# A change to a kernel

A Trainium2 kernel in Tile for eight cores. Each change is traced through the code before it is run; then its result is given, and at the end why.

## The inputs

From the reference program:

~~~python
D_MODEL = 1024
BATCH = 1
SEQ = 256
DEPTH = 1
HGRN_HEADS = 8
HGRN_DK = D_MODEL // HGRN_HEADS
HGRN_DV = D_MODEL // HGRN_HEADS
HGRN_CHUNK = 64
MOBA_HEADS = 8
MOBA_HD = D_MODEL // MOBA_HEADS
MOBA_BLOCK = 256
MOBA_TOPK = 3
MOBA_QCHUNK = 16
ROPE_THETA = 10000.0
D_FF = ((8 * D_MODEL + 3 * 256 - 1) // (3 * 256)) * 256
N_PROJ = 2 * HGRN_HEADS * HGRN_DK + 2 * HGRN_HEADS * HGRN_DV + 3 * MOBA_HEADS * MOBA_HD + 2 * D_MODEL
DN_ALPHA = (2.0 * DEPTH) ** 0.25
DN_BETA = (8.0 * DEPTH) ** -0.25
LN_EPS = 1e-5
RMS_EPS = 1e-6
kernel_name = 'hybrid_hgrn2_moba_deepnorm'
_drawn_inputs = setup_float32
def setup_float32(seed: int = 0) -> dict:
    key = jax.random.key(0)
    ks = jax.random.split(key, 16)
    def nrm(k, shape, scale):
        return jax.random.normal(k, shape, jnp.float32) * scale
    d_a = HGRN_HEADS * HGRN_DV
    d_b = MOBA_HEADS * MOBA_HD
    return {
        'x': nrm(ks[0], (BATCH, SEQ, D_MODEL), 1.0),
        'w_in': nrm(ks[1], (DEPTH, D_MODEL, N_PROJ), D_MODEL ** -0.5),
        'lb_logits': nrm(ks[2], (DEPTH + 1, HGRN_HEADS * HGRN_DK), 0.1),
        'hgrn_norm_w': 1.0 + nrm(ks[3], (DEPTH, d_a), 0.02),
        'w_branch_a': nrm(ks[4], (DEPTH, d_a, D_MODEL), d_a ** -0.5),
        'w_branch_b': nrm(ks[5], (DEPTH, d_b, D_MODEL), d_b ** -0.5),
        'b_gate': nrm(ks[6], (DEPTH, 2 * D_MODEL), 0.1),
        'w_out': nrm(ks[7], (DEPTH, D_MODEL, D_MODEL), D_MODEL ** -0.5 * DN_BETA),
        'ln1_w': 1.0 + nrm(ks[8], (DEPTH, D_MODEL), 0.02),
        'ln1_b': nrm(ks[9], (DEPTH, D_MODEL), 0.02),
        'w_ffn_in': nrm(ks[10], (DEPTH, D_MODEL, 2 * D_FF), D_MODEL ** -0.5),
        'w_ffn_down': nrm(ks[11], (DEPTH, D_FF, D_MODEL), D_FF ** -0.5 * DN_BETA),
        'ln2_w': 1.0 + nrm(ks[12], (DEPTH, D_MODEL), 0.02),
        'ln2_b': nrm(ks[13], (DEPTH, D_MODEL), 0.02),
    }
def setup_float32(seed=0):
    import zlib
    import numpy as np
    out = dict(_drawn_inputs(seed))
    spreads = {}
    factors = {'lb_logits': 8.0,
     'hgrn_norm_w': 24.97,
     'b_gate': 7.994,
     'ln1_w': 2.88,
     'ln1_b': 2.726,
     'ln2_w': 24.012,
     'ln2_b': 22.881,
     'w_branch_b': 3.19}
    for name, (base, spread) in spreads.items():
        noise = np.random.default_rng([zlib.crc32(name.encode()), seed]).standard_normal(out[name].shape)
        drawn = base * np.exp(spread * noise) if base else spread * noise
        out[name] = jnp.asarray(drawn.astype(out[name].dtype))
    for name, factor in factors.items():
        out[name] = (out[name] * factor).astype(out[name].dtype)
    return out
def setup_inputs():
    return {k: jnp.asarray(v).astype(jnp.bfloat16) for k, v in setup_float32(0).items()}
~~~

## The kernel

This version passes the check below.

~~~python
import numpy as np
import ml_dtypes
import concourse.bass as bass
import concourse.tile as tile
from concourse import mybir
from concourse.replica_groups import get_hbm_peer
BF = mybir.dt.bfloat16
F32 = mybir.dt.float32
A = mybir.AluOpType
AF = mybir.ActivationFunctionType
AX8 = ("core_a", "core_b", "hbm")
GROUP = [list(range(8))]
D = 1024
S = 256
NK = 8
FF = 2816
FC = FF // 8
ALPHA = 2.0 ** 0.25
LN_EPS = 1e-5
RMS_EPS = 1e-6
SCALE = 128 ** -0.5
LB_MIN = 5e-5
def input_shard_spec():
    return {
        "lb_logits": (None, AX8),
        "hgrn_norm_w": (None, AX8),
        "w_branch_a": (None, None, AX8),
        "w_branch_b": (None, None, AX8),
        "w_out": (None, None, AX8),
        "w_ffn_down": (None, AX8, None),
    }
def _rope_tables():
    half = 64
    inv = 10000.0 ** (-np.arange(half, dtype=np.float64) / half)
    ang = np.arange(S, dtype=np.float64)[None, :] * inv[:, None]
    c, s = np.cos(ang), np.sin(ang)
    t = np.concatenate([np.concatenate([c, c], 0), np.concatenate([-s, s], 0)], 1) * 128 ** -0.25
    return t.astype(ml_dtypes.bfloat16)
def _block_ones():
    i = np.arange(128) % 16
    return (i[:, None] == i[None, :]).astype(np.float32) / 1024
def kernel(tc: tile.TileContext, ins: dict, outs: list) -> None:
    nc = tc.nc
    V, SC, P, T, SY = nc.vector, nc.scalar, nc.gpsimd, nc.tensor, nc.sync
    out = outs[0]
    rope_d = nc.inline_tensor(_rope_tables(), name="rope_tab")
    bo_d = nc.inline_tensor(_block_ones(), name="blk_ones")
    with tc.sbuf_pool(name="sb", bufs=1) as sb, tc.psum_pool(name="ps", bufs=7) as pp, \
            tc.psum_pool(name="wp", bufs=1) as wpool:
        def tl(shape, dt, name):
            return sb.tile(shape, dt, name=name)
        def ps(name, dt=F32):
            n = 512 if dt == F32 else 1024
            return pp.tile([128, n], dt, name=name, tag="ps")
        xn = tl([128, 2, D], BF, "xn")
        xsrc = ins["x"][0].rearrange("(a p) d -> p a d", p=128)
        vrow = tl([19, 128], BF, "vrow")
        lrow = tl([2, 128], BF, "lrow")
        wz = tl([128, 512], BF, "wz")
        V.memset(wz[:], 0.0)
        rope = tl([128, 2, S], BF, "rope")
        SY.dma_start(out=rope[:], in_=rope_d[:, :].rearrange("p (c t) -> p c t", c=2))
        SY.dma_start(out=lrow[:], in_=ins["lb_logits"][:, :])
        for a in range(2):
            SC.dma_start(out=xn[:, a, :], in_=xsrc[:, a, :])
        pid = SY.partition_id()
        pid_p = P.partition_id()
        wr = ins["w_in"][0].rearrange("(k p) n -> p k n", p=128)
        G_HQ, G_HF, G_HI, G_HG, G_MQ, G_MK, G_MV, G_GA, G_GB = range(9)
        wt = {}
        pair, odd = (pid >> 1).with_bounds(max_val=3), pid & 1
        def load_group(g):
            t = tl([128, NK, 128], BF, f"w{g}")
            SY.dma_start(out=t[:], in_=wr[:, :, bass.ds(pid * 128 + g * 1024, 128)])
            wt[g] = t
        def load_pair(g0, g1):
            t = tl([128, NK, 256], BF, f"w{g0}")
            SY.dma_start(out=t[:], in_=wr[:, :, bass.ds(pair * 256 + odd * ((g1 - g0) * 1024) + g0 * 1024, 256)])
            wt[g0] = t
        def load_rows(r, v):
            SY.dma_start(out=vrow[r:r + v.shape[0], :], in_=v)
        def rows(nm):
            return ins[nm][0].rearrange("(r c) -> r c", c=128)
        load_group(G_HF)
        load_rows(0, rows("ln1_w"))
        load_pair(G_MQ, G_MK)
        load_rows(8, rows("ln1_b"))
        load_group(G_HQ)
        load_pair(G_HI, G_MV)
        load_rows(17, ins["b_gate"][0, bass.ds(pair * 256 + odd * 1024, 256)].rearrange("(a n) -> a n", a=2))
        load_rows(16, ins["hgrn_norm_w"][:, :])
        load_group(G_HG)
        wgate = tl([128, NK, 256], BF, "wgate")
        def load_gate(k0, k1):
            src = wr[:, k0:k1, bass.ds(pair * 256 + odd * 1024 + G_GA * 1024, 256)]
            SY.dma_start(out=wgate[:, k0:k1, :], in_=src)
        load_gate(0, 4)
        wb = {}
        def load_w(nm, gate):
            t = tl([128, NK, 128], BF, nm + "_t")
            if gate:
                gate(t[0:1, 0, 0:1])
            SY.dma_start(out=t[:], in_=ins[nm][0].rearrange("(p k) n -> p k n", k=NK))
            wb[nm] = t
        def v_gate(ap):
            V.memset(ap, 0.0)
        def s_gate(ap):
            SC.activation(ap, wz[0:1, 0:1], AF.Copy)
        wfi = tl([128, NK, 2, FC], BF, "wfi")
        wfd = tl([128, 3, D], BF, "wfd")
        bo = tl([128, 128], F32, "bo")
        lnv = tl([128, 4, 128], BF, "lnv")
        wfsrc = ins["w_ffn_in"][0].rearrange("(k p) n -> p k n", p=128)
        def load_wfi(k, n, eng=V):
            if eng is V:
                V.memset(wfi[0:1, k:k + n, 0, 0:1], 0.0)
            else:
                SC.activation(wfi[0:1, k:k + n, 0, 0:1], wz[0:1, 0:n].unsqueeze(2), AF.Copy)
            for i in range(k, k + n):
                SY.dma_start(out=wfi[:, i], in_=wfsrc[:, i, :].rearrange("p (j f) -> p j f", j=2)
                             [:, :, bass.ds(pid * FC, FC)])
        def load_wfi_half(k, j, gate=None):
            if gate:
                gate(wfi[0:1, k, j, 0:1])
            SY.dma_start(out=wfi[:, k, j, :], in_=wfsrc[:, k, j * FF:(j + 1) * FF][:, bass.ds(pid * FC, FC)])
        for j in range(2):
            load_wfi_half(2, j)
        def load_wfd():
            V.memset(wfd[0:1, 0, 0:1], 0.0)
            SY.dma_start(out=wfd[:, 0:2, :], in_=ins["w_ffn_down"][0, 0:256].rearrange("(k p) n -> p k n", p=128))
            V.memset(wfd[0:1, 2, 0:1], 0.0)
            SY.dma_start(out=wfd[0:96, 2, :], in_=ins["w_ffn_down"][0, 256:352])
        def load_tail():
            V.memset(bo[0:1, 0:1], 0.0)
            SY.dma_start(out=bo[:], in_=bo_d[:, :])
            for i, nm in enumerate(("ln1_w", "ln1_b", "ln2_w", "ln2_b")):
                v = ins[nm][0].rearrange("(j c) -> j c", c=128)
                V.memset(lnv[0:1, i, 0:1], 0.0)
                SY.dma_start(out=lnv[:, i, :], in_=v.unsqueeze(1).broadcast_to([8, 16, 128]))
        ident = tl([128, 128], BF, "ident")
        P.memset(ident[:], 1.0)
        P.affine_select(out=ident[:], in_=ident[:], compare_op=A.is_equal, fill=0.0, base=0,
                        pattern=[[-1, 128]], channel_multiplier=1)
        mneg = tl([128, 128], BF, "mneg")
        P.memset(mneg[:], 0.0)
        P.affine_select(out=mneg[:], in_=mneg[:], compare_op=A.is_ge, fill=-30000.0, base=0,
                        pattern=[[-1, 128]], channel_multiplier=1)
        m01 = tl([128, 128], BF, "m01")
        P.memset(m01[:], 1.0)
        P.affine_select(out=m01[:], in_=m01[:], compare_op=A.is_ge, fill=0.0, base=0,
                        pattern=[[1, 128]], channel_multiplier=-1)
        zrow = wz[0:1, 0:128]
        sel = tl([128, 240], BF, "sel")
        V.memset(sel[:], 0.0)
        V.tensor_copy(sel[:, 112:128], ident[:, 0:16])
        for r in range(1, NK):
            V.tensor_tensor(sel[:, 112:128], sel[:, 112:128], ident[:, 16 * r:16 * (r + 1)], A.add)
        kz, qz = [tl([128, 2, 8, 16], BF, n) for n in ("kz", "qz")]
        V.memset(kz[:, :, 4:8, :], 0.0)
        V.memset(qz[:, :, 0:4, :], 0.0)
        cst = tl([128, 8], F32, "cst")
        P.memset(cst[:, 0:1], 0.0)
        P.memset(cst[:, 1:2], LN_EPS)
        P.memset(cst[:, 2:3], -0.5)
        P.memset(cst[:, 3:4], RMS_EPS)
        P.memset(cst[:, 4:5], float(np.log(0.5)))
        xo = tl([128, 2, 128], BF, "xo")
        P.tensor_copy(xo[:], xn[:, :, bass.ds(pid_p * 128, 128)])
        a_hi = float(ml_dtypes.bfloat16(2 * ALPHA))
        al = [tl([128, 128], BF, f"al{i}") for i in range(2)]
        for t, v in zip(al, (a_hi, 2 * ALPHA - a_hi)):
            P.tensor_scalar(t[:], ident[:], v, None, A.mult)
        eps2 = tl([128, 2], F32, "eps2")
        P.memset(eps2[:], 0.0)
        P.memset(eps2[:, 1:2], LN_EPS * 128)
        H = range(2)
        yaA = [tl([128, NK, 128], BF, f"yaA{h}") for h in H]
        ybA = [tl([128, NK, 128], BF, f"ybA{h}") for h in H]
        gA = [tl([128, NK, 128], BF, f"gA{h}") for h in H]
        rA = [tl([128, NK, 128], BF, f"rA{h}") for h in H]
        stA = [tl([128, 6 * NK + 3], F32, f"stA{h}") for h in H]
        for t in stA:
            P.memset(t[:, 6 * NK:6 * NK + 2], 0.0)
            P.memset(t[:, 6 * NK + 2:6 * NK + 3], 4.0 * D * LN_EPS)
        rO = [tl([128, 128], BF, f"rO{h}") for h in H]
        pA = [tl([128, D], BF, f"pA{h}") for h in H]
        oA = [tl([128, D], BF, f"oA{h}") for h in H]
        QK, HV = [tl([128, 2, S], BF, n) for n in ("QK", "HV")]
        GG = [tl([128, 2, 128], BF, f"GG{h}") for h in H]
        shared = [t[:] for l in ((QK, HV), GG, yaA, ybA, gA, rA, rO, pA, oA) for t in l] + [t[:, 0:6 * NK] for t in stA]
        with tc.collective(replica_groups=GROUP, shared_outs=shared, sems=23) as cc:
            sems = list(cc.sems)
            def bcast(i, dst, src, wait=True, **kw):
                inc = cc.remote_dma_broadcast_einops(dst, src, remote_sem=sems[i], local_sem=sems[20], **kw)
                cc.wait_inc(sems[20], nc.gpsimd.remote_dma_broadcast_local_sem_inc, acquire_for_writing=[src])
                if wait:
                    cc.wait_inc(sems[i], inc, acquire=[dst])
            ET = mybir.EngineType
            def swap(i, dst, src):
                for arm in tc.SwitchCoreId([ET.Pool], n=128):
                    e = arm.logical % 2
                    peer = get_hbm_peer(arm.pa)
                    to = ((0x00ff, 1 - e, peer.peer_routing_id, peer.peer_pid),
                          (0xff00, e, arm.pa.rid, arm.pa.pnc))
                    cc.remote_dma_fused(
                        [bass.RemoteDMATransfer(
                            dma_engine_mask=m, srcs=[bass.Src(src[:, a, :])],
                            dsts=[bass.Dst(dst[:, e, :], rid=rid, pnc=pnc, write_sem=sems[i].sem)])
                            for m, a, rid, pnc in to], local_sem=sems[20])
                    cc.wait_inc(sems[20], 16, acquire_for_writing=[src[:]])
                cc.wait_inc(sems[i], 16, acquire=[dst[:]])
            man = tc.manual_schedule(engines={ET.PE, ET.Activation, ET.DVE, ET.Pool})
            man.__enter__()
            SC.preload_act_table_set("natural_log_exp_and_others")
            wps = wpool.tile([128, 512], F32, name="wps", tag="wp")
            def warm(n):
                for _ in range(n):
                    T.matmul(wps[:, 0:512], wz[:, 0:128], wz[:], start=True, stop=True)
            warm(6)
            xT = tl([128, NK, S], BF, "xT")
            for a in range(2):
                for q in range(2):
                    pt = ps(f"xt{a}{q}", BF)
                    for i in range(4):
                        k = 4 * q + i
                        T.transpose(pt[:, 128 * i:128 * (i + 1)], xn[:, a, 128 * k:128 * (k + 1)], ident[:])
                    dst = xT[:, 4 * q:4 * q + 4, 128 * a:128 * (a + 1)]
                    src = pt[:, 0:512].rearrange("p (k t) -> p k t", k=4)
                    if q == 0:
                        V.tensor_copy(dst, src)
                    else:
                        SC.activation(dst, src, AF.Copy)
            def projT(g, name, a=0):
                p = ps(name)
                for k in range(NK):
                    T.matmul(p[:, 0:S], wt[g][:, k, 128 * a:128 * (a + 1)], xT[:, k, :],
                             start=(k == 0), stop=(k == NK - 1))
                return p
            def projN(g, name, n=128):
                p = ps(name)
                for h in H:
                    for k in range(NK):
                        T.matmul(p[:, n * h:n * (h + 1)], xT[:, k, 128 * h:128 * (h + 1)], wt[g][:, k, :],
                                 start=(k == 0), stop=(k == NK - 1))
                return p
            pl = ps("pl", BF)
            T.transpose(pl[:, 0:2], lrow[:], ident[0:2, 0:2])
            lcol = tl([128, 2], F32, "lcol")
            V.tensor_copy(lcol[:], pl[:, 0:2])
            lt = tl([128, 8], F32, "lt")
            LD, LE, LP, LB, LBF, L1M = [slice(i, i + 1) for i in range(6)]
            V.tensor_tensor(lt[:, LD], lcol[:, 1:2], lcol[:, 0:1], A.subtract)
            V.tensor_scalar(lt[:, LD], lt[:, LD], 40.0, -40.0, A.min, A.max)
            SC.activation(lt[:, LE], lt[:, LD], AF.Exp)
            SC.activation(lt[:, LP], lt[:, LE], AF.Ln, bias=1.0)
            SC.activation(lt[:, LB], lt[:, LP], AF.Exp, scale=-1.0)
            p_hf = projT(G_HF, "p_hf")
            zc = tl([128, S], F32, "zc")
            V.tensor_scalar(zc[:], p_hf[:, 0:S], -40.0, None, A.max)
            V.tensor_scalar(lt[:, LBF], lt[:, LB], LB_MIN, None, A.max)
            V.tensor_tensor(lt[:, L1M], lt[:, LD], lt[:, LP], A.subtract)
            Ez = tl([128, S], F32, "Ez")
            SC.activation(Ez[:], zc[:], AF.Exp, scale=-1.0)
            l2 = tl([128, S], F32, "l2")
            SC.activation(l2[:], Ez[:], AF.Ln, scale=lt[:, LBF], bias=1.0)
            l1 = tl([128, S], F32, "l1")
            SC.activation(l1[:], Ez[:], AF.Ln, bias=1.0)
            SC.preload_act_table_set("exp_and_others")
            warm(3)
            p_qk0 = projT(G_MQ, "p_qk0", 0)
            p_qk = [p_qk0, [ps(f"p_qk1{u}") for u in H]]
            for u in H:
                for k in range(NK):
                    T.matmul(p_qk[1][u][:, 0:128], wt[G_MQ][:, k, 128:256], xT[:, k, 128 * u:128 * (u + 1)],
                             start=(k == 0), stop=(k == NK - 1))
            p_hq = projT(G_HQ, "p_hq")
            qkr = tl([128, 2, S], BF, "qkr")
            sw = tl([128, 2, S], BF, "sw")
            t0, t1 = [tl([128, 2, S], BF, f"qk_{i}") for i in range(2)]
            def qk_src(a, u):
                return (p_qk[0][:, 0:S], slice(0, S)) if a == 0 else \
                    (p_qk[1][u][:, 0:128], slice(128 * u, 128 * (u + 1)))
            def rope_swap(a, u=0):
                p, ts = qk_src(a, u)
                SC.activation(sw[64:128, a, ts], p[0:64], AF.Copy)
                SC.activation(sw[0:64, a, ts], p[64:128], AF.Copy)
            def rope_t0(a, u=0):
                p, ts = qk_src(a, u)
                V.tensor_tensor(t0[:, a, ts], p, rope[:, 0, ts], A.mult)
            def rope_t1(a):
                V.tensor_tensor(t1[:, a, :], sw[:, a, :], rope[:, 1, :], A.mult)
            def rope_add(a):
                V.tensor_tensor(qkr[:, a, :], t0[:, a, :], t1[:, a, :], A.add)
            rope_t0(0)
            G = tl([128, S], F32, "G")
            V.tensor_tensor_scan(G[:], l2[:], l1[:], 0.0, A.add, A.subtract)
            w1 = tl([128, S], F32, "w1")
            P.tensor_tensor(w1[:], zc[:], l1[:], A.add)
            Gv = G[:].rearrange("p (b s) -> p b s", s=16)
            aC = tl([128, S], F32, "aC")
            aCv = aC[:].rearrange("p (b s) -> p b s", s=16)
            rope_t0(1, 0)
            rope_t0(1, 1)
            V.tensor_tensor(aCv, Gv, Gv[:, :, 7:8].broadcast_to([128, 16, 16]), A.subtract)
            Mc = Gv[:, :, 7]
            ca = tl([128, 56], F32, "ca")
            M2 = Mc.rearrange("p (m u) -> p m u", u=2)
            M4 = Mc.rearrange("p (m u) -> p m u", u=4)
            M8 = Mc.rearrange("p (m u) -> p m u", u=8)
            c4 = lambda o: ca[:, o:o + 8].rearrange("p (m u) -> p m u", u=2)
            c8 = lambda o: ca[:, o:o + 8].rearrange("p (m u) -> p m u", u=4)
            kg = tl([128, S], F32, "kg")
            V.tensor_tensor(kg[:], w1[:], aC[:], A.add)
            P.tensor_tensor(ca[:, 0:8], M2[:, :, 1], M2[:, :, 0], A.subtract)
            P.tensor_tensor(c8(32), M8[:, :, 4:8], M8[:, :, 3:4].broadcast_to([128, 2, 4]), A.subtract)
            P.tensor_tensor(ca[:, 40:48], Mc[:, 7:8].broadcast_to([128, 8]), Mc[:, 0:8], A.subtract)
            P.tensor_tensor(ca[:, 48:56], Mc[:, 8:16], Mc[:, 7:8].broadcast_to([128, 8]), A.subtract)
            P.tensor_tensor(c4(8), M4[:, :, 1:2].broadcast_to([128, 4, 2]), M4[:, :, 0:2], A.subtract)
            P.tensor_tensor(c4(16), M4[:, :, 2:4], M4[:, :, 1:2].broadcast_to([128, 4, 2]), A.subtract)
            P.tensor_tensor(c8(24), M8[:, :, 3:4].broadcast_to([128, 2, 4]), M8[:, :, 0:4], A.subtract)
            rope_swap(0)
            rope_swap(1, 0)
            rope_swap(1, 1)
            cf = tl([128, 56], F32, "cf")
            SC.activation(cf[:], ca[:], AF.Exp)
            KC = tl([128, S], BF, "KC")
            SC.activation(KC[:], kg[:], AF.Exp, scale=-1.0, bias=lt[:, L1M])
            tq = tl([128, S], F32, "tq")
            SC.activation(tq[:], p_hq[:, 0:S], AF.Tanh, scale=0.5)
            eC = tl([128, S], BF, "eC")
            SC.activation(eC[:], aC[:], AF.Exp, bias=cst[:, 4:5])
            rope_t1(0)
            rope_add(0)
            rope_t1(1)
            V.memset(wgate[0:1, 4, 0:1], 0.0)
            load_gate(4, 8)
            load_wfi_half(3, 0)
            rope_add(1)
            q1 = tl([128, S], BF, "q1")
            V.scalar_tensor_tensor(q1[:], tq[:], 1.0, p_hq[:, 0:S], A.add, A.mult)
            hvl = tl([128, 2, S], BF, "hvl")
            p_hv = [ps(f"p_hv{h}") for h in H]
            for h in H:
                for k in range(NK):
                    T.matmul(p_hv[h][:, 0:S], xT[:, k, 128 * h:128 * (h + 1)], wt[G_HI][:, k, :],
                             start=(k == 0), stop=(k == NK - 1))
            def hv_copy(h):
                src = p_hv[h][:, 0:S].rearrange("p (a c) -> p a c", a=2)
                SC.activation(hvl[:, :, 128 * h:128 * (h + 1)], src, AF.Copy)
            for h in H:
                hv_copy(h)
            QC = tl([128, S], BF, "QC")
            V.tensor_tensor(QC[:], q1[:], eC[:], A.mult)
            load_wfi_half(3, 1, v_gate)
            KB = tl([128, 8, 2, 16], BF, "KB")
            KC2 = KC[:].rearrange("p (m u s) -> p m u s", u=2, s=16)
            V.tensor_copy(KB[:, :, 1, :], KC2[:, :, 1, :])
            def lvl(src, b, first, off, name, eng=V, t=None):
                n = 128 // b
                u = b // 16
                t = t or tl([128, n, u, 16], BF, name)[:]
                sv = src[:].rearrange("p (m w u s) -> p m w u s", w=2, u=u, s=16)
                eng.tensor_tensor(t, sv[:, :, 0 if first else 1],
                                  cf[:, off:off + n * u].rearrange("p (m u) -> p m u", u=u)
                                  .unsqueeze(3).broadcast_to([128, n, u, 16]), A.mult)
                return t.rearrange("p m u s -> p (m u s)") if b != 64 else None
            swap(17, QK, qkr)
            qr, kr = QK[:, 0, :], QK[:, 1, :]
            lvl(KC, 64, True, 24, "K64", P, kz[:, :, 0:4, :])
            V.tensor_tensor(KB[:, :, 0, :], KC2[:, :, 0, :],
                            cf[:, 0:8].unsqueeze(2).broadcast_to([128, 8, 16]), A.mult)
            K32 = lvl(KC, 32, True, 8, "K32", P)
            Q32 = lvl(QC, 32, False, 16, "Q32")
            lvl(QC, 64, False, 32, "Q64", P, qz[:, :, 4:8, :])
            swap(18, HV, hvl)
            load_w("w_branch_b", s_gate)
            load_w("w_branch_a", s_gate)
            K128 = lvl(KC, 128, True, 40, "K128", P)
            Q128 = lvl(QC, 128, False, 48, "Q128", P)
            KBf = KB[:].rearrange("p m u s -> p m (u s)")
            hv, mv = [HV[:, j, :].rearrange("p (h c) -> p h c", h=2) for j in range(2)]
            def hgrn_scores(h, a_ps=None):
                a_ps = a_ps or ps(f"a{h}")
                ze = [t[:, h].rearrange("p u s -> p (u s)") for t in (kz, qz)]
                T.matmul(a_ps[:, 0:128], wz[:, 0:128], wz[:, 0:128], start=True, stop=False)
                for b in range(2):
                    o = 32 * (2 * h + b)
                    T.matmul(a_ps[64 * b:64 * b + 32, 64 * b + 32:64 * b + 64], K32[:, o:o + 32], Q32[:, o:o + 32],
                             start=False, stop=False)
                for b in range(4):
                    m = 4 * h + b
                    t0 = 128 * h + 32 * b
                    T.matmul(a_ps[32 * b:32 * b + 16, 32 * b:32 * b + 16], KC[:, t0:t0 + 16], QC[:, t0:t0 + 16],
                             start=False, stop=False)
                    T.matmul(a_ps[32 * b:32 * b + 32, 32 * b + 16:32 * b + 32], KBf[:, m, :],
                             QC[:, t0 + 16:t0 + 32], start=False, stop=False)
                T.matmul(a_ps[:, 0:128], *ze, start=False, stop=True)
                return a_ps
            def hgrn_mask(h, a_ps):
                aT = tl([128, 128], BF, f"aT{h}")
                V.tensor_tensor(aT[:], a_ps[:, 0:128], m01[:], A.mult)
                return aT
            def hgrn_eps(h):
                o_ps = ps(f"o{h}")
                V.memset(o_ps[:, 128:129], (RMS_EPS * 128) ** 0.5)
                return o_ps
            def hgrn_mm(h, o_ps, aT, aT2):
                if h:
                    T.matmul(o_ps[:, 0:128], aT2[:], hv[:, 0, :], start=True, stop=False)
                T.matmul(o_ps[:, 0:128], aT[:], hv[:, h, :], start=(h == 0), stop=True)
            def hgrn_sq(h, o_ps):
                st = tl([128, 4], F32, f"rst{h}")
                sq = tl([128, 129], BF, f"rsq{h}")
                SC.activation(sq[:], o_ps[:, 0:129], AF.Square, scale=2 * 128 ** -0.5, accum_out=st[:, 0:1])
                P.tensor_tensor(st[:, 1:2], st[:, 0:1], cst[:, 2:3], A.pow)
                return st
            def diag(col, name):
                t = tl([128, 128], BF, name)
                V.tensor_scalar(t[:], ident[:], col, None, A.mult)
                return t
            def hgrn_u(h, o_ps, hgs):
                u = tl([128, 128], BF, f"u{h}")
                V.tensor_tensor(u[:], o_ps[:, 0:128], hgs[:], A.mult)
                return u
            def hgrn_send(h, u, dg):
                yt = ps(f"yt{h}")
                T.matmul(yt[:, 0:128], u[:], dg[:], start=True, stop=True)
                yT = tl([128, 128], BF, f"yaT{h}")
                V.tensor_scalar(yT[:], yt[:, 0:128], vcol[:, 16:17], None, A.mult)
                bcast(2 * h + 1, yaA[h][:], yT[:], repeat="R (a k) t -> S (R a) k t", sizes=dict(k=8))
            def att_scores(h):
                n = 128 * (h + 1)
                s_ps = ps(f"s{h}")
                T.matmul(s_ps[:, 0:n], qr[:, 128 * h:128 * (h + 1)], kr[:, 0:n], start=True, stop=False)
                T.matmul(s_ps[:, n - 128:n], ident[:], mneg[:], start=False, stop=True)
                return s_ps
            def att_max(h, s_ps):
                sm = tl([128, 4], F32, f"sm{h}")
                V.reduce_max(sm[:, 0:1], s_ps[:, 0:128 * (h + 1)], axis=mybir.AxisListType.X, negate=True)
                return sm
            def att_exp(h, s_ps, sm):
                n = 128 * (h + 1)
                pr = tl([128, n], BF, f"pr{h}")
                SC.activation(pr[:], s_ps[:, 0:n], AF.Exp, bias=sm[:, 0:1], accum_out=sm[:, 2:3])
                return pr, sm
            def att_tr(h, pr, dg, pt=None):
                n = 128 * (h + 1)
                pt = pt or ps(f"pt{h}")
                for j in range(h + 1):
                    T.matmul(pt[:, 128 * j:128 * (j + 1)], pr[:, 128 * j:128 * (j + 1)], dg[:], start=True, stop=True)
                pT = tl([128, n], BF, f"pT{h}")
                V.tensor_copy(pT[:], pt[:, 0:n])
                return pT
            def att_diag(h, sm):
                V.reciprocal(sm[:, 3:4], sm[:, 2:3])
                return diag(sm[:, 3:4], f"dp{h}")
            y_ps = [None, None]
            def att_mm(h, pT):
                y_ps[h] = ps(f"yb{h}")
                for j in range(h + 1):
                    T.matmul(y_ps[h][:, 0:128], mv[:, j, :], pT[:, 128 * j:128 * (j + 1)],
                             start=(j == 0), stop=(j == h))
            def att_send(h):
                yT = tl([128, 128], BF, f"ybT{h}")
                V.tensor_copy(yT[:], y_ps[h][:, 0:128])
                bcast(2 * h, ybA[h][:], yT[:], repeat="R (a k) t -> S (R a) k t", sizes=dict(k=8))
            def merge_mm(h, j):
                w, y = ((wb["w_branch_a"], yaA[h]), (wb["w_branch_b"], ybA[h]))[j]
                z = ps(f"z{j}{h}")
                for k in range(NK):
                    T.matmul(z[:, 0:128], w[:, k, :], y[:, k, :], start=(k == 0), stop=(k == NK - 1))
                return z
            m_ = {}
            def merge_mul(h, j, z):
                m_[h, j] = tl([128, 128], BF, f"m{j}{h}")
                V.scalar_tensor_tensor(m_[h, j][:], GG[h][:, j, :], 1.0, z[:, 0:128], A.add, A.mult)
            def merge_send(h):
                g = tl([128, 128], BF, f"g{h}")
                V.tensor_tensor(g[:], m_[h, 0][:], m_[h, 1][:], A.add)
                bcast(4 + h, gA[h][:], g[:], repeat="R (a k) t -> S (R a) k t", sizes=dict(k=8))
            p_hg = [None, None]
            hgs = [tl([128, 128], F32, f"hgs{h}") for h in H]
            th = [tl([128, 128], F32, f"th{h}") for h in H]
            def hg_mm(h):
                p_hg[h] = ps(f"p_hg{h}")
                for k in range(NK):
                    T.matmul(p_hg[h][:, 0:128], xT[:, k, 128 * h:128 * (h + 1)], wt[G_HG][:, k, :],
                             start=(k == 0), stop=(k == NK - 1))
                SC.activation(th[h][:], p_hg[h][:, 0:128], AF.Tanh, scale=0.5)
                if h == 0:
                    load_wfi_half(7, 0, s_gate)
            def hg_mul(h):
                V.scalar_tensor_tensor(hgs[h][:], th[h][:], 1.0, p_hg[h][:, 0:128], A.add, A.mult)
            p_g = [wps, None]
            vgb = tl([128, 2], F32, "vgb")
            def gate_mm(h, a, k0, k1):
                dst = p_g[h][:, 128 * a:128 * (a + 1)]
                for k in range(k0, k1):
                    T.matmul(dst, wgate[:, k, 128 * a:128 * (a + 1)], xT[:, k, 128 * h:128 * (h + 1)],
                             start=(k == 0), stop=(k == NK - 1))
            ggl = [tl([128, 2, 128], BF, f"ggl{h}") for h in H]
            def gate_send(h):
                for a in range(2):
                    SC.activation(ggl[h][:, a, :], p_g[h][:, 128 * a:128 * (a + 1)], AF.Tanh, scale=0.5,
                                  bias=vgb[:, a:a + 1])
                    if (h, a) == (1, 0):
                        load_wfi(1, 1, SC)
            o0 = hgrn_eps(0)
            s0 = att_scores(0)
            s1 = att_scores(1)
            sm0 = att_max(0, s0)
            e0 = att_exp(0, s0, sm0)
            sm1 = att_max(1, s1)
            e1 = att_exp(1, s1, sm1)
            a0 = hgrn_scores(0)
            hg_mm(0)
            V.reciprocal(e0[1][:, 3:4], e0[1][:, 2:3])
            aT0 = hgrn_mask(0, a0)
            dp0 = diag(e0[1][:, 3:4], "dp0")
            a1 = ps("a1")
            pv = ps("pv", BF)
            hgrn_mm(0, o0, aT0, None)
            pT0 = att_tr(0, e0[0], dp0)
            rsq0 = hgrn_sq(0, o0)
            load_wfi(0, 1, SC)
            hg_mul(0)
            gate_mm(0, 0, 0, 4)
            att_mm(0, pT0)
            att_send(0)
            u0 = hgrn_u(0, o0, hgs[0])
            gate_mm(0, 0, 4, 8)
            T.transpose(pv[:, 0:19], vrow[:], ident[0:19, 0:19])
            vcol = tl([128, 17], F32, "vcol")
            SC.activation(vcol[:, 0:8], pv[:, 0:8], AF.Copy, scale=-1.0)
            SC.activation(vcol[:, 8:17], pv[:, 8:17], AF.Copy)
            SC.activation(vgb[:], pv[:, 17:19], AF.Copy, scale=0.5)
            dg0 = diag(rsq0[:, 1:2], "dg0")
            dp1 = att_diag(1, e1[1])
            o1 = hgrn_eps(1)
            a2 = ps("a2")
            pt1 = ps("pt1")
            gate_mm(0, 1, 0, 4)
            hgrn_send(0, u0, dg0)
            gate_mm(0, 1, 4, 8)
            gate_send(0)
            load_w("w_out", s_gate)
            swap(19, GG[0], ggl[0])
            hgrn_scores(1, a1)
            T.matmul(a2[:, 0:128], K128, Q128, start=True, stop=True)
            aT2 = tl([128, 128], BF, "aT2")
            SC.activation(aT2[:], a2[:, 0:128], AF.Copy)
            aT1 = hgrn_mask(1, a1)
            pT1 = att_tr(1, e1[0], dp1, pt1)
            hg_mm(1)
            hgrn_mm(1, o1, aT1, aT2)
            rsq1 = hgrn_sq(1, o1)
            att_mm(1, pT1)
            att_send(1)
            hg_mul(1)
            load_wfi_half(7, 1, v_gate)
            u1 = hgrn_u(1, o1, hgs[1])
            zb, za = merge_mm(0, 1), merge_mm(0, 0)
            merge_mul(0, 1, zb)
            dg1 = diag(rsq1[:, 1:2], "dg1")
            merge_mul(0, 0, za)
            p_g[1] = wps
            gate_mm(1, 0, 0, 8)
            merge_send(0)
            hgrn_send(1, u1, dg1)
            gate_mm(1, 1, 0, 8)
            gate_send(1)
            SC.preload_act_table_set("silu_and_others")
            swap(16, GG[1], ggl[1])
            wo = wb["w_out"]
            rN = [tl([128, 128], BF, f"rN{h}") for h in H]
            def mix_mm(h):
                rn = ps(f"rn{h}")
                for i in range(2):
                    T.matmul(rn[:, 0:128], al[i][:], xo[:, h, :], start=(i == 0), stop=False)
                for k in range(NK):
                    T.matmul(rn[:, 0:128], gA[h][:, k, :], wo[:, k, :], start=False, stop=(k == NK - 1))
                return rn
            def mix(h, rn):
                st = tl([128, 6], F32, f"pst{h}")
                V.bn_stats(out=st[:], in_=rn[:, 0:128])
                bcast(8 + h, stA[h][:, 0:6 * NK].rearrange("p (r f) -> p r f", f=6), st[:], repeat="R p f -> S p R f")
                V.tensor_scalar(rN[h][:], rn[:, 0:128], -1.0, None, A.mult)
                bcast(6 + h, rA[h][:], rN[h][:], repeat="R p c -> S p R c")
            def ln1_stats(h):
                o = tl([128, 3], F32, f"ln1{h}")
                V.bn_aggr(out=o[:, 0:2], in_=stA[h][:])
                P.tensor_tensor(o[:, 2:3], o[:, 1:2], cst[:, 2:3], A.pow)
                return o[:, 0:1], o[:, 2:3]
            def center(eng, dst, src, o):
                eng.tensor_scalar(dst, src, *o, A.add, A.mult)
            xh = [tl([128, 128], BF, f"xh{h}") for h in H]
            def send_own(h):
                bcast(10, rO[h][:], xh[h][:], rearrange="R (S p) c -> S (R p) c", wait=False)
                if h:
                    cc.wait_inc(sems[10], 32, acquire=[t[:] for t in rO])
            def ffn_mm(h, x, k0, k1, hp=None, js=range(2)):
                hp = hp or [ps(f"h{j}{h}") for j in range(2)]
                for i in range(k0, k1):
                    k = KO[h][i]
                    for j in js:
                        T.matmul(hp[j][:, 0:FC], x[:, k, :], wfi[:, k, j, :], start=(i == 0), stop=(i == NK - 1))
                return hp
            KO = ((0, 1, 2, 3, 7, 4, 5, 6), (0, 1, 7, 6, 2, 3, 4, 5))
            def ffn_act(h, hp):
                s = tl([128, FC], BF, f"fs{h}")
                SC.activation(s[:], hp[0][:, 0:FC], AF.Silu)
                act = tl([128, FC], BF, f"act{h}")
                V.tensor_tensor(act[:], hp[1][:, 0:FC], s[:], A.mult)
                return act
            def ffn_tr(h, act, dve=False):
                at = ps(f"at{h}", BF)
                T.transpose(at[:, 0:128], act[:, 0:128], ident[:])
                T.transpose(at[:, 128:256], act[:, 128:256], ident[:])
                T.transpose(at[0:96, 256:384], act[:, 256:352], ident[:])
                aT = tl([128, 3, 128], BF, f"actT{h}")
                V.tensor_copy(aT[:, 0:2, :], at[:, 0:256].rearrange("p (f t) -> p f t", f=2))
                if dve:
                    V.tensor_copy(aT[0:96, 2, :], at[0:96, 256:384])
                else:
                    SC.activation(aT[0:96, 2, :], at[0:96, 256:384], AF.Copy)
                return aT
            def ffn_down(aT, dps, c0, f0=0, f1=3):
                w = 512 // len(dps)
                for f in range(f0, f1):
                    kk = 128 if f < 2 else 96
                    for u, dp in enumerate(dps):
                        T.matmul(dp[:, 0:w], aT[0:kk, f, :], wfd[0:kk, f, c0 + w * u:c0 + w * (u + 1)],
                                 start=(f == 0), stop=(f == 2))
            parts = [tl([128, D], BF, f"part{h}") for h in H]
            def part_send(h, sem, c0, c1, wait=True):
                bcast(sem, pA[h][:, c0:c1], parts[h][:, c0:c1], rearrange="R (S p) c -> S (R p) c", wait=wait)
            x1o = [tl([128, 128], F32, f"x1o{h}") for h in H]
            def own_w(h):
                V.scalar_tensor_tensor(x1o[h][:], rO[h][:], -1.0, lnv[:, 0, :], A.mult, A.mult)
            def own_b(h):
                V.tensor_tensor(x1o[h][:], x1o[h][:], lnv[:, 1, :], A.add)
            yp, z, fst = {}, {}, {}
            def final_sum(h):
                yp[h] = ps(f"yp{h}")
                for j in range(NK):
                    T.matmul(yp[h][:, 0:128], sel[:, 112 - 16 * j:240 - 16 * j], pA[h][:, 128 * j:128 * (j + 1)],
                             start=(j == 0), stop=(j == NK - 1))
            def final_res(h):
                z[h] = tl([128, 128], F32, f"z2{h}")
                fst[h] = tl([128, 2], F32, f"fst{h}")
                V.scalar_tensor_tensor(z[h][:], x1o[h][:], ALPHA, yp[h][:, 0:128], A.mult, A.add,
                                       accum_out=fst[h][:, 0:1])
            def final_sq(h):
                sq = tl([128, 128], BF, f"fsq{h}")
                V.scalar_tensor_tensor(sq[:], z[h][:], 1.0, z[h][:], A.mult, A.mult, accum_out=fst[h][:, 1:2])
            def final_stat(h):
                T.matmul(bp[h][:, 0:2], bo[:], fst[h][:], start=False, stop=True)
            fob = [tl([128, 128], BF, f"fob{h}") for h in H]
            fo = [tl([128, 128], F32, f"fo{h}") for h in H]
            fl = [tl([128, 4], F32, f"fln{h}") for h in H]
            def final_ln(h):
                o = fl[h]
                V.tensor_scalar(o[:, 1:2], bp[h][:, 0:1], bp[h][:, 0:1], bp[h][:, 1:2], A.mult, A.subtract)
                SC.activation(o[:, 3:4], o[:, 1:2], AF.Ln, scale=-1.0)
                SC.activation(o[:, 2:3], o[:, 3:4], AF.Exp, scale=-0.5)
            def final_mul(h):
                V.scalar_tensor_tensor(fo[h][:], z[h][:], bp[h][:, 0:1], lnv[:, 2, :], A.subtract, A.mult)
            def final_out(h):
                ob = fob[h]
                V.scalar_tensor_tensor(ob[:], fo[h][:], fl[h][:, 2:3], lnv[:, 3, :], A.mult, A.add)
                n = h + 1
                for i, sem in enumerate(((14,), (15, 11))[h]):
                    q, c = slice(128 // n * i, 128 // n * (i + 1)), slice(D // n * i, D // n * (i + 1))
                    bcast(sem, oA[h][:, c], ob[q, :], repeat="R (j p) c -> S (R p) (j c)", sizes=dict(j=NK // n))
                    SY.dma_start(out=out[0, 128 * h:128 * (h + 1), c], in_=oA[h][:, c])
            zb = merge_mm(1, 1)
            mix(0, mix_mm(0))
            za = merge_mm(1, 0)
            merge_mul(1, 1, zb)
            merge_mul(1, 0, za)
            merge_send(1)
            load_wfi(4, 3)
            warm(4)
            so0 = ln1_stats(0)
            xn1 = [tl([128, NK, 128], BF, f"xn1{h}") for h in H]
            x1T = [tl([128, NK, 128], BF, f"x1T{h}") for h in H]
            xt = {}
            def x1n(h, k, so, eng=V):
                center(eng, xn1[h][:, k:k + 2, :], rA[h][:, k:k + 2, :], so)
            def x1tr(h, *ks):
                for k in ks:
                    T.transpose(xt[h, k], xn1[h][:, k, :], ident[:])
            def x1t(h, k):
                dst, w, b = x1T[h][:, k, :], vcol[:, k:k + 1], vcol[:, 8 + k:9 + k]
                if k % 2:
                    SC.activation(dst, xt[h, k], AF.Identity, scale=w, bias=b)
                else:
                    V.tensor_scalar(dst, xt[h, k], w, b, A.mult, A.add)
            xtb = [ps(f"xtb{i}", BF) for i in range(4)]
            for h in H:
                for k in range(NK):
                    xt[h, k] = xtb[(0, 1, 0, 1, 2, 3, 2, 3)[k]][:, 0:128]
            x1n(0, 0, so0)
            x1n(0, 6, so0, P)
            x1n(0, 2, so0)
            x1tr(0, 0, 1)
            rn1 = mix_mm(1)
            hp0 = [ps(f"h{j}0") for j in range(2)]
            hp1 = [rn1, wps]
            x1t(0, 1)
            x1t(0, 0)
            x1n(0, 4, so0)
            mix(1, rn1)
            load_wfd()
            ffn_mm(0, x1T[0], 0, 1, hp0)
            x1tr(0, 2, 3)
            x1t(0, 3)
            x1t(0, 2)
            ffn_mm(0, x1T[0], 1, 2, hp0)
            x1tr(0, 6, 7)
            x1t(0, 7)
            x1t(0, 6)
            so1 = ln1_stats(1)
            ffn_mm(0, x1T[0], 2, 3, hp0)
            x1tr(0, 4, 5)
            x1t(0, 5)
            x1t(0, 4)
            ffn_mm(0, x1T[0], 3, 6, hp0)
            x1n(1, 0, so1)
            x1n(1, 6, so1, P)
            x1tr(1, 0, 1)
            x1n(1, 2, so1)
            load_tail()
            x1t(1, 1)
            x1t(1, 0)
            ffn_mm(0, x1T[0], 6, 7, hp0)
            x1tr(1, 6, 7)
            x1t(1, 7)
            x1t(1, 6)
            x1n(1, 4, so1)
            ffn_mm(0, x1T[0], 7, 8, hp0)
            x1tr(1, 2, 3)
            x1t(1, 3)
            x1t(1, 2)
            act0 = ffn_act(0, hp0)
            ffn_mm(1, x1T[1], 0, 2, hp1)
            x1tr(1, 4, 5)
            x1t(1, 5)
            x1t(1, 4)
            for h, so in ((0, so0), (1, so1)):
                center(P, xh[h][:], rN[h][:], so)
                send_own(h)
            ffn_mm(1, x1T[1], 2, 4, hp1)
            aT0 = ffn_tr(0, act0)
            ffn_mm(1, x1T[1], 4, 6, hp1)
            ffn_mm(1, x1T[1], 6, 8, hp1, (0,))
            ffn_mm(1, x1T[1], 6, 8, hp1, (1,))
            s1 = tl([128, FC], BF, "fs1")
            act1 = tl([128, FC], BF, "act1")
            at1 = ps("at1", BF)
            aT1 = tl([128, 3, 128], BF, "actT1")
            CS = (slice(0, 256), slice(256, FC))
            SC.activation(s1[:], hp1[0][:, 0:FC], AF.Silu)
            dn0 = ps("dn0")
            ffn_down(aT0, [dn0], 0)
            for c in CS:
                V.tensor_tensor(act1[:, c], hp1[1][:, c], s1[:, c], A.mult)
            SC.activation(parts[0][:, 0:512], dn0[:, 0:512], AF.Copy)
            part_send(0, 12, 0, 512, wait=False)
            dn0b = [ps(f"dn0b{u}") for u in range(2)]
            ffn_down(aT0, dn0b, 512, 0, 1)
            for f in range(2):
                T.transpose(at1[:, 128 * f:128 * (f + 1)], act1[:, 128 * f:128 * (f + 1)], ident[:])
            V.tensor_copy(aT1[:, 0:2, :], at1[:, 0:256].rearrange("p (f t) -> p f t", f=2))
            at1b = ps("at1b", BF)
            T.transpose(at1b[0:96, 0:128], act1[:, 256:352], ident[:])
            V.tensor_copy(aT1[0:96, 2, :], at1b[0:96, 0:128])
            own_w(0)
            own_w(1)
            ffn_down(aT0, dn0b, 512, 1, 3)
            SC.activation(parts[0][:, 512:768], dn0b[0][:, 0:256], AF.Copy)
            V.tensor_copy(parts[0][:, 768:1024], dn0b[1][:, 0:256])
            part_send(0, 12, 512, 1024, wait=False)
            cc.wait_inc(sems[12], 32, acquire=[pA[0][:]])
            for n in range(2):
                for u in range(2):
                    dp = ps(f"dp{n}{u}1")
                    for f in range(3):
                        kk = 128 if f < 2 else 96
                        T.matmul(dp[:, 0:256], aT1[0:kk, f, :],
                                 wfd[0:kk, f, 512 * n + 256 * u:512 * n + 256 * (u + 1)],
                                 start=(f == 0), stop=(f == 2))
                    c0 = 512 * n + 256 * u
                    dst = parts[1][:, c0:c0 + 256]
                    if u == 0:
                        V.tensor_copy(dst, dp[:, 0:256])
                    else:
                        SC.activation(dst, dp[:, 0:256], AF.Copy)
                    if n:
                        part_send(1, 21 + u, c0, c0 + 256)
                if n == 0:
                    part_send(1, 13, 0, 512)
                    own_b(0)
                    own_b(1)
            SC.preload_act_table_set("natural_log_exp_and_others")
            bp = [ps(f"bp2{h}") for h in H]
            final_sum(0)
            for h in H:
                T.matmul(bp[h][:, 0:2], bo[:], eps2[:], start=True, stop=False)
            final_res(0)
            final_sq(0)
            final_sum(1)
            final_stat(0)
            final_res(1)
            final_ln(0)
            final_sq(1)
            final_stat(1)
            final_mul(0)
            final_out(0)
            final_ln(1)
            final_mul(1)
            final_out(1)
            P.memset(fob[1][64:65, 0:1], 0.0)
            man.__exit__(None, None, None)
~~~

## The check

Each version is built for the chip and then run in the instruction-level simulator with its race detector on. The run must end, and the outputs must be finite and agree with the reference within bounds. A version can fail by a data race, a semaphore race, a deadlock, NaN or inf, wrong values, a read of memory that it has not written, or a refusal by the build. The simulator fills memory that was never written with NaN and refuses most reads of bytes that still belong to an earlier tile. Tile gives a tile its slot at its first write; tiles of one tag take their slots in the order in which the code first writes them, while other ready work may be reordered; a deadlock over slots is found when the kernel is built.

## Change 1, to the kernel above

~~~diff
--- before.py
+++ after.py
@@ -170,9 +170,11 @@
         al = [tl([128, 128], BF, f"al{i}") for i in range(2)]
         for t, v in zip(al, (a_hi, 2 * ALPHA - a_hi)):
             P.tensor_scalar(t[:], ident[:], v, None, A.mult)
-        eps2 = tl([128, 2], F32, "eps2")
-        P.memset(eps2[:], 0.0)
-        P.memset(eps2[:, 1:2], LN_EPS * 128)
+        e_hi = float(ml_dtypes.bfloat16(LN_EPS))
+        epsr = tl([1, 2, 2], BF, "epsr")
+        P.memset(epsr[:], 0.0)
+        P.memset(epsr[:, 0, 1:2], e_hi)
+        P.memset(epsr[:, 1, 1:2], LN_EPS - e_hi)
         H = range(2)
         yaA = [tl([128, NK, 128], BF, f"yaA{h}") for h in H]
         ybA = [tl([128, NK, 128], BF, f"ybA{h}") for h in H]
@@ -188,7 +190,7 @@
         QK, HV = [tl([128, 2, S], BF, n) for n in ("QK", "HV")]
         GG = [tl([128, 2, 128], BF, f"GG{h}") for h in H]
         shared = [t[:] for l in ((QK, HV), GG, yaA, ybA, gA, rA, rO, pA, oA) for t in l] + [t[:, 0:6 * NK] for t in stA]
-        with tc.collective(replica_groups=GROUP, shared_outs=shared, sems=23) as cc:
+        with tc.collective(replica_groups=GROUP, shared_outs=shared, sems=25) as cc:
             sems = list(cc.sems)
             def bcast(i, dst, src, wait=True, **kw):
                 inc = cc.remote_dma_broadcast_einops(dst, src, remote_sem=sems[i], local_sem=sems[20], **kw)
@@ -632,8 +634,8 @@
                         T.matmul(dp[:, 0:w], aT[0:kk, f, :], wfd[0:kk, f, c0 + w * u:c0 + w * (u + 1)],
                                  start=(f == 0), stop=(f == 2))
             parts = [tl([128, D], BF, f"part{h}") for h in H]
-            def part_send(h, sem, c0, c1, wait=True):
-                bcast(sem, pA[h][:, c0:c1], parts[h][:, c0:c1], rearrange="R (S p) c -> S (R p) c", wait=wait)
+            def part_send(h, sem, c0, c1):
+                bcast(sem, pA[h][:, c0:c1], parts[h][:, c0:c1], rearrange="R (S p) c -> S (R p) c")
             x1o = [tl([128, 128], F32, f"x1o{h}") for h in H]
             def own_w(h):
                 V.scalar_tensor_tensor(x1o[h][:], rO[h][:], -1.0, lnv[:, 0, :], A.mult, A.mult)
@@ -668,10 +670,9 @@
             def final_out(h):
                 ob = fob[h]
                 V.scalar_tensor_tensor(ob[:], fo[h][:], fl[h][:, 2:3], lnv[:, 3, :], A.mult, A.add)
-                n = h + 1
-                for i, sem in enumerate(((14,), (15, 11))[h]):
-                    q, c = slice(128 // n * i, 128 // n * (i + 1)), slice(D // n * i, D // n * (i + 1))
-                    bcast(sem, oA[h][:, c], ob[q, :], repeat="R (j p) c -> S (R p) (j c)", sizes=dict(j=NK // n))
+                for i, sem in enumerate(((14, 24), (15, 11))[h]):
+                    q, c = slice(64 * i, 64 * (i + 1)), slice(512 * i, 512 * (i + 1))
+                    bcast(sem, oA[h][:, c], ob[q, :], repeat="R (j p) c -> S (R p) (j c)", sizes=dict(j=4))
                     SY.dma_start(out=out[0, 128 * h:128 * (h + 1), c], in_=oA[h][:, c])
             zb = merge_mm(1, 1)
             mix(0, mix_mm(0))
@@ -766,7 +767,7 @@
             for c in CS:
                 V.tensor_tensor(act1[:, c], hp1[1][:, c], s1[:, c], A.mult)
             SC.activation(parts[0][:, 0:512], dn0[:, 0:512], AF.Copy)
-            part_send(0, 12, 0, 512, wait=False)
+            part_send(0, 12, 0, 512)
             dn0b = [ps(f"dn0b{u}") for u in range(2)]
             ffn_down(aT0, dn0b, 512, 0, 1)
             for f in range(2):
@@ -780,44 +781,42 @@
             ffn_down(aT0, dn0b, 512, 1, 3)
             SC.activation(parts[0][:, 512:768], dn0b[0][:, 0:256], AF.Copy)
             V.tensor_copy(parts[0][:, 768:1024], dn0b[1][:, 0:256])
-            part_send(0, 12, 512, 1024, wait=False)
-            cc.wait_inc(sems[12], 32, acquire=[pA[0][:]])
-            for n in range(2):
-                for u in range(2):
-                    dp = ps(f"dp{n}{u}1")
-                    for f in range(3):
-                        kk = 128 if f < 2 else 96
-                        T.matmul(dp[:, 0:256], aT1[0:kk, f, :],
-                                 wfd[0:kk, f, 512 * n + 256 * u:512 * n + 256 * (u + 1)],
-                                 start=(f == 0), stop=(f == 2))
-                    c0 = 512 * n + 256 * u
-                    dst = parts[1][:, c0:c0 + 256]
-                    if u == 0:
-                        V.tensor_copy(dst, dp[:, 0:256])
-                    else:
-                        SC.activation(dst, dp[:, 0:256], AF.Copy)
-                    if n:
-                        part_send(1, 21 + u, c0, c0 + 256)
-                if n == 0:
+            part_send(0, 23, 512, 1024)
+            for c0, w, eng in ((0, 256, V), (256, 256, SC), (512, 256, V), (768, 128, V), (896, 128, SC)):
+                dp = ps(f"dp{c0}")
+                for f in range(3):
+                    kk = 128 if f < 2 else 96
+                    T.matmul(dp[:, 0:w], aT1[0:kk, f, :], wfd[0:kk, f, c0:c0 + w], start=(f == 0), stop=(f == 2))
+                dst = parts[1][:, c0:c0 + w]
+                if eng is V:
+                    V.tensor_copy(dst, dp[:, 0:w])
+                else:
+                    SC.activation(dst, dp[:, 0:w], AF.Copy)
+                if c0 == 256:
                     part_send(1, 13, 0, 512)
                     own_b(0)
                     own_b(1)
+                if c0 == 512:
+                    part_send(1, 21, 512, 768)
+                if c0 == 896:
+                    part_send(1, 22, 768, 1024)
             SC.preload_act_table_set("natural_log_exp_and_others")
             bp = [ps(f"bp2{h}") for h in H]
+            for h in H:
+                for i in range(2):
+                    T.matmul(bp[h][:, 0:2], m01[0:1, :], epsr[:, i, :], start=(i == 0), stop=False)
             final_sum(0)
-            for h in H:
-                T.matmul(bp[h][:, 0:2], bo[:], eps2[:], start=True, stop=False)
             final_res(0)
             final_sq(0)
             final_sum(1)
             final_stat(0)
             final_res(1)
+            final_sq(1)
             final_ln(0)
-            final_sq(1)
+            final_mul(0)
             final_stat(1)
-            final_mul(0)
+            final_ln(1)
             final_out(0)
-            final_ln(1)
             final_mul(1)
             final_out(1)
             P.memset(fob[1][64:65, 0:1], 0.0)
~~~

### Trace

1. The diff in order.
 - `eps2` [128,2] F32 becomes `epsr` [1,2,2] BF, filled by three `P.memset` calls.
 - `sems=23` becomes `sems=25`, so indices 23 and 24 exist.
 - `part_send` loses its `wait` argument.
 - `final_out` splits both halves: (14, 24) for h=0, (15, 11) for h=1, 64 rows of `ob` and 512 columns of `oA[h]` each.
 - `part_send(0, 12, 0, 512)` now waits; the second send of `parts[0]` moves to semaphore 23, and the combined `wait_inc(sems[12], 32, ...)` goes.
 - The down projection for h=1 becomes five pieces: tag "ps", names dp0, dp256, dp512, dp768, dp896.
 - The `bp` seed is two K=1 matmuls ahead of `final_sum(0)`, and the final steps change order.

2. Does `m01[0:1, :]` hold ones? `m01` is set to 1.0, then `affine_select` keeps elements where `j - p >= 0` (`pattern=[[1, 128]]`, `channel_multiplier=-1`). Row p=0 keeps j = 0..127, so all 128 are 1.0. `m01` has its own name in a `bufs=1` pool and nothing overwrites it.

3. Seed value. `epsr` is zeroed, then (0,1) gets `e_hi` and (1,1) gets `LN_EPS - e_hi`. For i=0 the output is [0, e_hi] on 128 partitions; i=1 adds [0, lo], giving [0, about 1e-5]. The old seed was `bo` times `LN_EPS * 128`: each column of `bo` has 8 entries of 1/1024, and 8 · 128 / 1024 = 1. The values agree, up to a bf16 residue of the low part.

4. Operands. lhsT is [1,128] BF and rhs [1,2] BF, both starting at partition 0; the output is `bp[h][:, 0:2]`, 128 partitions of fp32. Both inputs are in SBUF, so the pairing is legal for TensorE. Short contractions already occur (K=2 with `lrow`, K=19 with `vrow`).

5. Do the flags keep the sum? i=0 has `start=True`, which by the Trainium skill's PSUM page clears the bits of the 2 KiB bank over the written quadrants, here all four, and overwrites. i=1 has `start=False` and adds. `final_stat` then adds with `start=False, stop=True`. Each `ps()` PSUM tile fills one bank (512 fp32), so `final_sum` starts no group inside it. The group mixes bf16 and fp32 inputs, but the accumulator is fp32 in all three matmuls, and matmuls complete in program order. No low-precision accumulation arises.

6. Is `eps2` still named anywhere? Its only reader was the removed matmul with `bo[:], eps2[:]`. `bo` is still read in `final_stat`, after `load_tail` filled it.

7. Semaphores. Remote indices in use were 0..19, 21 and 22, with 20 local. Index 12 now receives one broadcast, index 23 the other, 24 the second piece of output h=0. The removed wait of 32 covered two broadcasts, so one raises it by 16, which is the `inc` that `bcast` waits for when `wait=True`. Previously two sends filled one count; now each wait has its own semaphore and no foreign increment can satisfy it. Local semaphore 20 is awaited after every send, as the `bcast` body shows.

8. Waits removed: `wait_inc(sems[12], 32, acquire=[pA[0][:]])`. Who now protects the read of `pA[0]` in `final_sum(0)`? `part_send(0, 12, 0, 512)` acquires columns 0..511 and `part_send(0, 23, 512, 1024)` acquires 512..1023. Together these are all 1024 columns, before `final_sum(0)`.

9. Could the earlier wait on 12 hang? Each core sends its own first half before it waits for the others. The send of that half needs only `dn0` and the copy by `SC`, both free of this wait. The second half's send stands behind it in code order, but nobody's first half depends on any second half. All eight cores run the same order, so no circle forms.

10. Five pieces by hand. c0=0: w=256, V copies to 0..255. c0=256: SC copies 256..511, then semaphore 13 sends 0..511. c0=512: V copies 512..767, semaphore 21 sends 512..767. c0=768: w=128, V copies 768..895, no send. c0=896: SC copies 896..1023, semaphore 22 sends 768..1023. Every sent column is written earlier. Reads of `aT1` and `wfd` use 96 partitions for f=2, which are the written ones.

11. Does the PSUM name "dp0" clash with the SBUF tile "dp0" made by `diag`? "w1" already names both the HF weights and an F32 tile within one pool, so a repeated name is accepted, and the new tile carries tag "ps". No refusal follows from the printed lines.

12. Slots of tag "ps", seven. Before the tail the seven are xtb0..3, rn1, h00, h10. at0, dn0, dn0b0, dn0b1, at1, at1b can take the six freed by `act0` and the `x1t` copies. The next first writes are dp0, dp256, dp512, dp768, dp896, bp20, bp21, yp0, yp1. Each older tile's last reader (V or SC copy, or the Silu on rn1) stands earlier in code and needs no later tile. At the end only bp20, bp21, yp0, yp1 must live together: four of seven. Seeding `bp` before `yp0` changes the first-write order but blocks nothing.

13. Final order. PE: seeds, sum 0, sum 1, stat 0, stat 1. V: res 0, sq 0, res 1, sq 1, ln 0, mul 0, ln 1, out 0, mul 1, out 1. stat 0 needs sq 0, res 1 needs sum 1, ln 0 needs stat 0, stat 1 needs sq 1, ln 1 needs stat 1, out 0 needs the Exp of ln 0. Every need is earlier in its own queue's chain, so no cycle. `fo`, `fl`, `z`, `fst` and `fob` are separate per h, so moving `final_ln(1)` ahead of `final_out(0)` overwrites nothing.

14. Output h=0. i=0: rows 0..63 of `ob`, as j=4 and p=16, go to (R p)=128 rows by (j c)=512 columns, 0..511. `sel` puts column chunk j at rows 16j..16j+15, so rows 0..63 are chunks 0..3. i=1: rows 64..127 are chunks 4..7, columns 512..1023. The DMA to `out` reads exactly the acquired slice, and the two pieces are disjoint. h=1 resolves to the same ranges as before. The closing `P.memset` on `fob[1]` still follows the last send.

15. Weighing. The riskiest new access is the read of `pA[0]` after the combined wait was dropped; `inc = cc.remote_dma_broadcast_einops(...)` with `cc.wait_inc(sems[i], inc, acquire=[dst])`, run for both 12 and 23, closes it. The K=1 seed is second and closes by the value count of step 3 and the flags of step 5. What remains is unseen collective internals. The forecast is a pass.

Verdict before the run: it passes the check (chance of passing: 90 in 100).

### Result

The version deadlocked.

~~~text
concourse.bass_interp.DeadlockException: Deadlock detected!
Tile m01_1712 (needed by I-1713, InstTensorScalarPtr from kernel.py::478) is waiting for a slot of tag 'm01' (without tag= or offset=, a tile's tag is its name) of pool 'sb' (bufs=1); all of that tag's slots are held by m01_147.
If the tiles on a line above must be live at the same time, raise bufs= for their tag or give some of them another tag.
Core 0, ins I-1715, InstTensorTensor from kernel.py::481 deadlocked waiting for instruction I-1713, InstTensorScalarPtr from kernel.py::478 to complete in instruction I-1715
Core 0, ins I-1716, InstRemoteDMABroadcastHostgenTriggerAnt from kernel.py::196 deadlocked waiting for instruction I-1715, InstTensorTensor from kernel.py::481 to complete in instruction I-1716
Core 0, ins I-1717, InstRemoteWaitInc from kernel.py::197 deadlocked waiting for instruction I-1715, InstTensorTensor from kernel.py::481 to complete in instruction I-1717
Core 0, ins I-1717, InstRemoteWaitInc from kernel.py::197 deadlocked waiting for instruction I-1716, InstRemoteDMABroadcastHostgenTriggerAnt from kernel.py::196 to start in instruction I-1717
Core 0, ins I-1718, InstRemoteWaitInc from kernel.py::199 deadlocked waiting for instruction I-1716, InstRemoteDMABroadcastHostgenTriggerAnt from kernel.py::196 to complete in instruction I-1718
Core 0, ins I-1718, InstRemoteWaitInc from kernel.py::199 deadlocked waiting for instruction I-1717, InstRemoteWaitInc from kernel.py::197 to start in instruction I-1718
Core 0, ins I-1719, InstMemset from kernel.py::116 deadlocked waiting for instruction I-1715, InstTensorTensor from kernel.py::481 to start in instruction I-1719
Core 0, ins I-1720, InstDMACopy from kernel.py::120 deadlocked waiting for instruction I-1719, InstMemset from kernel.py::116 to complete in instruction I-1720
Core 0, ins I-1721, InstDMACopy from kernel.py::120 deadlocked waiting for instruction I-1719, InstMemset from kernel.py::116 to complete in instruction I-1721
[cut]
~~~

## Trying a fix

The message says `m01_1712`, needed by I-1713, waits for the one slot of tag `m01` in pool `sb`, held by `m01_147`. `m01_147` is the causal mask. `merge_mul` names its product `f"m{j}{h}"`, so j=0, h=1 also gives `m01`; step 2 missed this. Before the change the mask's last reader was `hgrn_mask(1, a1)`, ahead of `merge_mul(1, 0, za)`. The new `T.matmul(bp[h][:, 0:2], m01[0:1, :], ...)` keeps the mask until the tail. That seed follows the exchanges that need `merge_send(1)`, whose add I-1715 waits for I-1713: a circle. The list is cut after I-1721. A repair can give both tiles separate slots. Renaming the products does so and keeps the seed; `m00`, `m10` and `m11` meet no other printed name.

~~~diff
--- before.py
+++ after.py
@@ -475,5 +475,5 @@
             m_ = {}
             def merge_mul(h, j, z):
-                m_[h, j] = tl([128, 128], BF, f"m{j}{h}")
+                m_[h, j] = tl([128, 128], BF, f"mg{j}{h}")
                 V.scalar_tensor_tensor(m_[h, j][:], GG[h][:, j, :], 1.0, z[:, 0:128], A.add, A.mult)
             def merge_send(h):
~~~

The four products become `mg00`, `mg10`, `mg01` and `mg11`, names used nowhere else, so the mask can live until the seeds. One more [128, 128] BF tile takes 256 bytes per partition; the large printed tiles sum to well under the usable SBUF. The deadlock could have hidden a fault in semaphores 23 and 24 or in the tail's order, but the counts, the acquired columns and the seven "ps" slots recount cleanly. A pass is likely. Chance of passing: 91 in 100.

The patched version passed the check.

The run confirms that separate slots for the mask and the product end the deadlock, and that the K=1 seed, semaphores 23 and 24 and the new tail order pass the check; it says nothing of timing, and the patched version was not run on a chip. The patch cures the fault and gives up no part of the change, only 256 bytes per partition. Renaming the mask would serve as well.

## Why change 1 failed

The deciding rule is in the message: "without tag= or offset=, a tile's tag is its name". With `bufs=1`, a later tile of the same name gets its slot only after the last read of the earlier one.

Before the change program order protected the shared name: `hgrn_mask(1, a1)` was the mask's last read, and it stands ahead of `merge_mul(1, 0, za)`. The new read of `m01[0:1, :]` in the tail took that protection away.

On a chip. The build stops while the instructions are being ordered, so no program exists and nothing reaches a chip.

The trace in hindsight. Step 2 went wrong: "`m01` has its own name in a `bufs=1` pool and nothing overwrites it." Only literal names were considered, and the f-string in `merge_mul` was not expanded for the call `merge_mul(1, 0, za)`.

Step 11 came close. It noted that "w1" names two tiles of one pool and concluded only that a repeated name is accepted. It did not ask what sharing one slot requires, namely that the first tile's last read comes before the second's first write. Step 12 then counted only the "ps" slots, though the change lengthened the life of an `sb` tile.

Step 9 treats `wait_inc` as a point where a core waits in code order. It only declares a count, and the later readers of `pA[0]` are what wait. Its conclusion is unaffected. Step 7's "awaited after every send" is the same slip: only a later write of the source, or the end of the kernel, waits for semaphore 20. Step 15 repeats the error of step 2 when it closes the K=1 seed by its values and flags alone, without the life of `m01`.

To carry over. When a change adds a later read of an existing tile in a `bufs=1` pool, expand every f-string tile name in that pool over its loop and call values. A tile of the same resulting tag whose first write stands in the code after the existing tile's first write and ahead of the new read must wait for that read. If the new read in turn waits for that write, by data or by the order of an engine's instructions, the build deadlocks.
